# A change to a kernel

A Trainium2 kernel in raw Bass. Each change is traced through the code before it is run; then its result is given, and at the end why.

## The inputs

From the reference program:

~~~python
D_MODEL = 2048
BATCH = 1
SEQ = 256
DEPTH = 1
CHUNK = 64
NORM_EPS = 1e-6
RWKV_HEAD_DIM = 64
RWKV_HEADS = D_MODEL // RWKV_HEAD_DIM
RWKV_DECAY_LORA = 96
RWKV_AAA_LORA = 96
RWKV_GATE_LORA = 256
RWKV_GN_EPS = 64e-5
GDN_HEAD_DIM = 128
GDN_HEADS = D_MODEL // GDN_HEAD_DIM
GDN_CONV = 4
D_FF = -(-8 * D_MODEL // (3 * 256)) * 256
RWKV_SPLITS = (D_MODEL, D_MODEL, D_MODEL, RWKV_DECAY_LORA, RWKV_AAA_LORA, RWKV_GATE_LORA)
RWKV_COLS = sum(RWKV_SPLITS)
IN_SPLITS = (RWKV_COLS, 3 * D_MODEL, D_MODEL, GDN_HEADS, GDN_HEADS, D_MODEL, D_MODEL)
IN_COLS = sum(IN_SPLITS)
kernel_name = 'hybrid_rwkv7_gdn_sandwich_block'
_drawn_inputs = setup_inputs
def setup_inputs(seed: int = 0) -> dict:
    key = jax.random.key(seed)
    ks = jax.random.split(key, 26)
    L, D = DEPTH, D_MODEL
    nrm = lambda kk, shape, s: s * jax.random.normal(kk, shape, jnp.float32)
    gain = lambda kk, shape: 1.0 + nrm(kk, shape, 0.05)
    dt = jnp.exp(jax.random.uniform(ks[21], (L, GDN_HEADS), jnp.float32, math.log(1e-3), math.log(1e-1)))
    return {
        'x': nrm(ks[0], (BATCH, SEQ, D), 1.0),
        'norm_mix_pre': gain(ks[1], (L, D)),
        'norm_mix_post': gain(ks[2], (L, D)),
        'norm_ffn_pre': gain(ks[3], (L, D)),
        'norm_ffn_post': gain(ks[4], (L, D)),
        'w_in': nrm(ks[5], (L, D, IN_COLS), D ** -0.5),
        'rwkv_mix': jax.random.uniform(ks[6], (L, RWKV_COLS), jnp.float32),
        'rwkv_w0': jnp.linspace(-5.0, 1.0, D, dtype=jnp.float32)[None, :] + nrm(ks[7], (L, D), 0.1),
        'rwkv_w2': nrm(ks[8], (L, RWKV_DECAY_LORA, D), 0.1 * RWKV_DECAY_LORA ** -0.5),
        'rwkv_a0': nrm(ks[9], (L, D), 0.1),
        'rwkv_a2': nrm(ks[10], (L, RWKV_AAA_LORA, D), 0.1 * RWKV_AAA_LORA ** -0.5),
        'rwkv_g2': nrm(ks[11], (L, RWKV_GATE_LORA, D), RWKV_GATE_LORA ** -0.5),
        'rwkv_k_k': 0.85 + nrm(ks[12], (L, D), 0.05),
        'rwkv_k_a': gain(ks[13], (L, D)),
        'rwkv_r_k': nrm(ks[14], (L, RWKV_HEADS, RWKV_HEAD_DIM), 0.1),
        'rwkv_ln_w': gain(ks[15], (L, D)),
        'rwkv_ln_b': nrm(ks[16], (L, D), 0.02),
        'gdn_conv_w': nrm(ks[17], (L, GDN_CONV, 3 * D), GDN_CONV ** -0.5),
        'gdn_a_log': jnp.log(jax.random.uniform(ks[18], (L, GDN_HEADS), jnp.float32, 1.0, 16.0)),
        'gdn_dt_bias': dt + jnp.log(-jnp.expm1(-dt)),
        'gdn_norm_w': gain(ks[19], (L, GDN_HEAD_DIM)),
        'w_out': nrm(ks[20], (L, D, D), D ** -0.5),
        'ffn_w_gate': nrm(ks[22], (L, D, D_FF), D ** -0.5),
        'ffn_w_up': nrm(ks[23], (L, D, D_FF), D ** -0.5),
        'ffn_w_down': nrm(ks[24], (L, D_FF, D), D_FF ** -0.5),
    }
def setup_inputs(seed=0):
    import zlib
    import numpy as np
    out = dict(_drawn_inputs(seed))
    spreads = {}
    factors = {'rwkv_w2': 8.0, 'rwkv_k_k': 4.411, 'rwkv_ln_b': 5.102}
    for name, (base, spread) in spreads.items():
        noise = np.random.default_rng([zlib.crc32(name.encode()), seed]).standard_normal(out[name].shape)
        drawn = base * np.exp(spread * noise) if base else spread * noise
        out[name] = jnp.asarray(drawn.astype(out[name].dtype))
    for name, factor in factors.items():
        out[name] = (out[name] * factor).astype(out[name].dtype)
    return out
~~~

## The kernel

This version passes the check below. Parts that the changes do not touch are left out, as marked.

~~~python
from contextlib import ExitStack
import math
import numpy as np
import concourse.bass as bass
from concourse import mybir
F32 = mybir.dt.float32
F32R = mybir.dt.float32r
I32 = mybir.dt.int32
ALU = mybir.AluOpType
ACT = mybir.ActivationFunctionType
AX = mybir.AxisListType
P = 128
D = 2048
T = 256
NT = T // P
KC = D // P
NU = D // P
CH = 64
RH = 64
BK = 32
FF = 5632
FB = FF // 512
FKC = FF // P
LORA_W, LORA_A, LORA_G = 96, 96, 256
COL_LORA = 3 * D
COL_QKV = 3 * D + LORA_W + LORA_A + LORA_G
COL_Z = COL_QKV + 3 * D
COL_BETA = COL_Z + D
COL_GATE = COL_BETA + 32
NORM_EPS = 1e-6
GN_EPS = 64e-5
KAPPA = math.exp(-0.5)
PW = 384
QU = 24
QL = 16
LW = 480
QBUF = 4
LEAD = 2
FIRST = 18
(MIX_R, MIX_K, MIX_V, W0, A0, K_K, K_A, R_K) = range(8)
TAP = (8, 11, 16, 19)
NORM1, NORM2 = 14, 15
OMM, OKA, HW0, HA0 = 22, 25, 26, 27
NPAR = 28
class Steps:
    def __init__(self, sem, names):
        self.sem, self.names, self.n, self.next = sem, list(names), len(names), 0
        assert len(set(names)) == len(names)
    def at(self, name):
        assert self.names[self.next] == name, (name, self.names[self.next])
        self.next = (self.next + 1) % self.n
        return 1
    def after(self, name, unit=0, lag=0):
        return unit * self.n + (self.names.index(name) + 1 - lag * self.n)
    def step(self, name, ins):
        ins.then_inc(self.sem, self.at(name))
def rsqrt_names(tag):
    return [f"{tag}{i}" for i in range(11)]
def rsqrt(nc, dve, done, tag, unit, y, v, t, lag=0):
    names = iter(rsqrt_names(tag))
    def step(ins):
        name = next(names)
        done.step(name, ins)
        dve.wait_ge(done.sem, done.after(name, unit, lag))
    step(nc.vector.tensor_scalar(y.bitcast(I32), v.bitcast(I32), -0.5, 1597463007.0, ALU.mult, ALU.add))
    step(nc.vector.tensor_scalar(v, v, -0.5, None, ALU.mult))
    for _ in range(3):
        step(nc.vector.tensor_tensor(t, y, y, ALU.mult))
        step(nc.vector.tensor_tensor(t, t, v, ALU.mult))
        step(nc.vector.scalar_tensor_tensor(y, t, 1.5, y, ALU.add, ALU.mult))
def build(nc, a, out):
    with ExitStack() as ctx:
        def sb(name, shape, dt=F32, c=ctx):
            return c.enter_context(nc.sbuf_tensor(name, shape, dt))
        def sem(name):
            return ctx.enter_context(nc.semaphore(name))
        ps = ctx.enter_context(nc.psum_tensor("ps", [P, 8, 512], F32))
# ... lines 78 to 90 left out
        hi_ready, lo_ready = sem("hi_ready"), sem("lo_ready")
# ... lines 92 to 97 left out
        def mb(name, shape, dt=F32):
            return sb(name, shape, dt, mix_ctx)
        raw = [mb(f"raw{i}", [P, 8, PW]) for i in range(3)]
        pu = mb("pu", [P, NT, 3 * PW])
        hi = [mb(f"hi{i}", [P, 2, PW], F32R) for i in range(QBUF)]
        lo = [mb(f"lo{i}", [P, 2, PW], F32R) for i in range(QBUF)]
        tlw = mb("tlw", [LORA_W, T])
        tla = mb("tla", [LORA_A, T])
        tlg = mb("tlg", [P, 2, T])
        bg = mb("bg", [P, NT, 2, NU])
        up_masks = mb("up_masks", [P, 2, P])
        strict_up = up_masks[:, 0, :]
        cum_up = up_masks[:, 1, :]
        strict_lo = mb("strict_lo", [P, P])
        fold2 = mb("fold2", [P, 2, CH])
        lev = mb("lev", [P, 5, BK])
        eye = mb("eye", [P, BK])
        ones = mb("ones", [P, 1])
        halves = mb("halves", [P, 1])
        headsel = mb("headsel", [P, 2])
        eps4 = mb("eps4", [P, 4])
        st_scale = mb("st_scale", [P, 6])
        st_eps = mb("st_eps", [P, 6])
        restart = mb("restart", [P, T])
        gnw = mb("gnw", [P, P])
        def columns(j, u):
            if j == 0:
                return [u * P, D + u * P, 2 * D + u * P]
            if j == 1:
                return [COL_QKV + u * P, COL_QKV + D + u * P, COL_QKV + 2 * D + u * P]
            return [COL_Z + u * P, COL_GATE + u * P, COL_GATE + D + u * P]
        def load_unit_weights(sp, u):
            for i in range(6):
                j, half = i // 2, i % 2
                fill = 4 + i
                sp.wait_ge(lo_ready, 24 * u + (4 * fill - 8))
                for seg, col in enumerate(columns(j, u)):
                    sp.dma_start(raw[fill % 3][:, :, seg * P:(seg + 1) * P],
                                 w_in3[:, 8 * half:8 * half + 8, bass.ds(col, P)]
                                 ).then_inc(weights_in[fill % 3], 16)
        def count(u, q):
            return q if u is None else QU * u + (QL + q)
        def raw_quantum(u, q):
            if u is None:
                return raw[(q // 4) % 3][:].rearrange("p a b -> p (a b)")[:, LW * (q % 4):LW * (q % 4) + LW]
            return raw[(q // 4 + 1) % 3][:, 2 * (q % 4):2 * (q % 4) + 2, :]
        def split_of(tiles_, u, q):
            if u is None:
                return tiles_[q % QBUF][:].rearrange("p a b -> p (a b)")[:, 0:LW]
            return tiles_[q % QBUF][:]
        def split_hi(act, u, q):
            fill = q // 4 + (0 if u is None else 4)
            arrived = 48 * (fill // 3 + 1)
            act.wait_ge(weights_in[fill % 3], arrived if u is None else 96 * u + arrived)
            if not (u is None and q < QBUF):
                act.wait_ge(quantum_done, count(u, q + 1 - QBUF))
            nc.scalar.activation(split_of(hi, u, q), raw_quantum(u, q), ACT.Copy).then_inc(hi_ready, 1)
        def split_lo(dve, u, q):
            dve.wait_ge(hi_ready, count(u, q + 1))
            nc.vector.tensor_tensor(split_of(lo, u, q), raw_quantum(u, q),
                                    split_of(hi, u, q).bitcast(F32), ALU.subtract).then_inc(lo_ready, 1)
        def product(o, kc, t, high, low):
            xs = slice(t * P, (t + 1) * P)
            nc.tensor.matmul(o, xh[:, kc, xs], high, start=kc == 0, stop=False)
            nc.tensor.matmul(o, xh[:, kc, xs], low, start=False, stop=False)
            return nc.tensor.matmul(o, xl[:, kc, xs], high, start=False, stop=kc == KC - 1)
        def project(pe, u, q):
            j = q // 8
            if q % 8 == 0 and not (isinstance(u, int) and u + j == 0):
                pe.wait_ge(pass_out, 3 * u + (2 + j))
            pe.wait_ge(lo_ready, count(u, q + 1))
            for k in range(2):
                for t in range(NT):
                    last = product(ps[:, 6 + t, 0:PW], 2 * (q % 8) + k, t, hi[q % QBUF][:, k, :], lo[q % QBUF][:, k, :])
            last.then_inc(quantum_done, 1)
        def project_lora(pe, q):
            pe.wait_ge(lo_ready, count(None, q + 1))
            for t in range(NT):
                last = product(ps[:, 4 + t, 0:LW], q, t, split_of(hi, None, q), split_of(lo, None, q))
            last.then_inc(quantum_done, 1)
        def take_out(act, u, j):
            act.wait_ge(quantum_done, count(u, 8 * (j + 1)))
            for t in range(NT):
                last = nc.scalar.activation(pu[:, t, (j % 3) * PW:(j % 3 + 1) * PW], ps[:, 6 + t, 0:PW], ACT.Copy)
            last.then_inc(pass_out, 1)
        def pass_columns(u, j):
            return 3 * u + (3 + j)
        G8 = range(KC // 2)
        pre_dve = Steps(sem("pre_dve"), ["par", "var0"] + rsqrt_names("rs0_") + ["xs0", "var1"] + rsqrt_names("rs1_") + ["xs1"]
                        + [f"lo{g}" for g in G8]
                        + ["omm", "oka", "hw0", "ha0", "lomm0", "lomm1", "lomm2", "lomm3", "gnw"]
                        + ["shift0", "shift1", "shift2", "shift3", "tlg", "beta", "y", "ymax", "yabs", "sp", "g"])
        pre_act = Steps(sem("pre_act"), ["ss0", "ss1"] + [f"hi{g}" for g in G8]
                        + ["un0", "un1", "un2", "un3", "tlw", "tla", "tlg", "beta", "alog", "exp", "ln"])
        pre_pe = Steps(sem("pre_pe"), ["par"] + [f"x{g}" for g in G8] + ["lora"])
        def transpose_x_pe(pe, done, src, read_out, groups=G8):
            for g in groups:
                if g >= 4:
                    pe.wait_ge(read_out.sem, read_out.after(f"lo{g - 4}"))
                for k in range(2):
                    for t in range(NT):
                        last = nc.tensor.transpose(ps[:, g % 4, k * T + t * P:k * T + (t + 1) * P],
                                                   src[:, t, (2 * g + k) * P:(2 * g + k + 1) * P], ident[:])
                done.step(f"x{g}", last)
        def transpose_x_act(act, done, turned, weight, groups=G8):
            for g in groups:
                act.wait_ge(turned.sem, turned.after(f"x{g}"))
                for k in range(2):
                    kc = 2 * g + k
                    last = nc.scalar.activation(xh[:, kc, :], ps[:, g % 4, k * T:(k + 1) * T], ACT.Copy,
                                                scale=par[:, weight, kc:kc + 1])
                done.step(f"hi{g}", last)
        def transpose_x_dve(dve, done, high, weight, groups=G8):
            for g in groups:
                dve.wait_ge(high.sem, high.after(f"hi{g}"))
                for k in range(2):
                    kc = 2 * g + k
                    last = nc.vector.scalar_tensor_tensor(
                        xl[:, kc, :], ps[:, g % 4, k * T:(k + 1) * T], par[:, weight, kc:kc + 1],
                        xh[:, kc, :].bitcast(F32), ALU.mult, ALU.subtract)
                done.step(f"lo{g}", last)
        w2s = mb("w2s", [LORA_W, P])
        a2s = mb("a2s", [LORA_A, P])
# ... lines 221 to 223 left out
        def load_lora(eng, u):
            eng.dma_start(w2s[:], a["rwkv_w2"][0][:, bass.ds(u * P, P)]).then_inc(lora_in, 16)
            eng.dma_start(a2s[:], a["rwkv_a2"][0][:, bass.ds(u * P, P)]).then_inc(lora_in, 16)
        def load_gate(eng, u):
            g2 = a["rwkv_g2"][0].rearrange("(k p) n -> p k n", p=P)
            eng.dma_start(g2s[:], g2[:, :, bass.ds(u * P, P)]).then_inc(gate_in, 16)
        def load_lnw(eng, u):
            eng.dma_start(lnw[:], a["rwkv_ln_w"][0][bass.ds(u * P, P)].partition_broadcast(P)).then_inc(lnw_in, 16)
        def load_lnb(eng, u):
            eng.dma_start(lnb[:], a["rwkv_ln_b"][0][bass.ds(u * P, P)].partition_broadcast(P)).then_inc(lnb_in, 16)
        N_SMALL = 7
        N_ROWS = 14
        with ExitStack() as c1:
            def tb(name, shape, dt=F32):
                return sb(name, shape, dt, c1)
            xt = tb("xt", [P, NT, D])
            junk = tb("junk", [P, D])
# ... lines 241 to 254 left out
            def rows(v):
                return v.rearrange("(u p) -> u p", p=P)
            mix = a["rwkv_mix"][0]
            with nc.Block() as block:
                @block.sync
                def _(sp):
                    for t in range(NT):
                        sp.dma_start(xt[:, t, :], a["x"][0][t * P:(t + 1) * P, :]).then_inc(x_in[t], 16)
                    for fill in range(4):
                        if fill >= 3:
                            sp.wait_ge(lo_ready, 4 * fill - 8)
                        for at, col, n in ((0, COL_LORA, 224), (224, COL_LORA + 224, 224), (448, COL_BETA, 32)):
                            to = raw[fill % 3][:].rearrange("p a b -> p (a b)")[:, 0:4 * LW]
                            sp.dma_start(to.rearrange("p (k n) -> p k n", k=4)[:, :, at:at + n],
                                         w_in3[:, 4 * fill:4 * fill + 4, col:col + n]
                                         ).then_inc(weights_in[fill % 3], 16)
                    load_unit_weights(sp, 0)
                @block.gpsimd
                def _(pool):
                    made = [0]
                    def chain(ins):
                        made[0] += 1
                        ins.then_inc(masks_made, 1)
                        pool.wait_ge(masks_made, made[0])
                    def keep(tile, pattern, base, cm, op=ALU.is_ge, fill=0.0):
                        chain(nc.gpsimd.affine_select(out=tile, in_=tile, compare_op=op, fill=fill, base=base,
                                                      pattern=pattern, channel_multiplier=cm))
                    def chunks(tile):
                        return tile.rearrange("p (b j) -> p b j", j=CH)
                    chain(nc.gpsimd.memset(ident[:], 0.0))
                    keep(ident[:], [[-1, P]], 0, 1, ALU.not_equal, 1.0)
# ... lines 286 to 293 left out
                    def fold(dst, tile):
                        chain(nc.gpsimd.tensor_tensor(dst, tile[:, 0:BK], tile[:, BK:2 * BK], ALU.add))
                        for q in (2, 3):
                            chain(nc.gpsimd.tensor_tensor(dst, dst, tile[:, BK * q:BK * q + BK], ALU.add))
# ... lines 298 to 303 left out
                        keep(v[:, :, 0, :], [[-2 * m, nb], [0, m]], -m, 1)
                        keep(v[:, :, 0, :], [[2 * m, nb], [0, m]], 2 * m - 1, -1)
                        fold(lev[:, i, :], wide)
                    fold(eye[:], ident)
                    chain(nc.gpsimd.memset(ones[:], 1.0))
                    chain(nc.gpsimd.memset(halves[:], 0.5))
                    chain(nc.gpsimd.memset(headsel[:], 1.0))
                    keep(headsel[:, 0:1], [[0, 1]], RH - 1, -1)
                    keep(headsel[:, 1:2], [[0, 1]], -RH, 1)
                    chain(nc.gpsimd.memset(restart[:], 1.0))
                    chain(nc.gpsimd.memset(restart[:].rearrange("p (c j) -> p c j", j=CH)[:, :, 0:1], 0.0))
                    nc.gpsimd.memset(eps4[:, 0:2], 1e-6)
                    nc.gpsimd.memset(eps4[:, 2:4], 4e-6)
                    nc.gpsimd.memset(st_scale[:, 0:4], 1.0 / RH)
                    nc.gpsimd.memset(st_scale[:, 4:6], 1.0 / P)
                    nc.gpsimd.memset(st_eps[:, 0:4], GN_EPS)
                    nc.gpsimd.memset(st_eps[:, 4:6], NORM_EPS)
                @block.scalar
                def _(act):
                    A, D_, Pe = pre_act, pre_dve, pre_pe
                    vecs = [mix[0:D], mix[D:2 * D], mix[2 * D:3 * D], a["rwkv_w0"][0], a["rwkv_a0"][0],
                            a["rwkv_k_k"][0], a["rwkv_k_a"][0], a["rwkv_r_k"][0].rearrange("h n -> (h n)")]
                    act.dma_start(prow[1][96:112, :], rows(a["norm_mix_pre"][0])).then_inc(rows_in, 16)
                    act.dma_start(prow[1][112:128, :], rows(a["norm_ffn_pre"][0])).then_inc(rows_in, 16)
                    conv = a["gdn_conv_w"][0]
                    for i in range(2):
                        act.dma_start(prow[1][48 * i:48 * i + 48, :], rows(conv[i])).then_inc(rows_in, 16)
                        act.dma_start(prow[2][48 * i:48 * i + 48, :], rows(conv[2 + i])).then_inc(rows_in, 16)
                    for i, v in enumerate(vecs):
                        act.dma_start(prow[0][16 * i:16 * i + 16, :], rows(v)).then_inc(rows_in, 16)
                    for t in range(NT):
                        act.wait_ge(x_in[t], 16)
                        if t:
                            act.wait_ge(A.sem, A.after("ss0"))
                        A.step(f"ss{t}", nc.scalar.activation(junk[:], xt[:, t, :], ACT.Square,
                                                              accum_out=ss[:, t:t + 1]))
                    for q in range(QBUF):
                        split_hi(act, None, q)
                    transpose_x_act(act, A, Pe, NORM1)
                    split_hi(act, None, QBUF)
                    with nc.allow_non_contiguous_dma(reason="a few hundred single values"):
                        for i, (c0, n) in enumerate(lora_cols):
                            act.dma_start(lmix[0:n, i:i + 1],
                                          mix[3 * D + c0:3 * D + c0 + n].rearrange("(p a) -> p a", a=1)
                                          ).then_inc(small_in, 16)
                    act.dma_start(alog[:], a["gdn_a_log"][0].partition_broadcast(P)).then_inc(small_in, 16)
                    act.dma_start(dtb[:], a["gdn_dt_bias"][0].partition_broadcast(P)).then_inc(small_in, 16)
                    act.dma_start(gnw[:], a["gdn_norm_w"][0].partition_broadcast(P)).then_inc(small_in, 16)
                    for q in range(5, QL):
                        split_hi(act, None, q)
                    load_lora(act, 0)
                    load_gate(act, 0)
                    load_lnw(act, 0)
                    load_lnb(act, 0)
                    for q in range(2):
                        split_hi(act, 0, q)
                    act.wait_ge(quantum_done, QL)
                    for t in range(NT):
                        nc.scalar.activation(lp[:, t, :], ps[:, 4 + t, 0:LW], ACT.Copy).then_inc(pass_out, 1)
                    for q in range(2, 6):
                        split_hi(act, 0, q)
                    act.wait_ge(Pe.sem, Pe.after("lora"))
                    act.wait_ge(D_.sem, D_.after("lomm3"))
                    for i, (_, n) in enumerate(lora_cols):
                        A.step(f"un{i}", nc.scalar.activation(
                            lf[0:n, i, :], ps[0:n, i // 2, (i % 2) * T:(i % 2 + 1) * T], ACT.Copy,
                            scale=lomm[0:n, i:i + 1]))
                    split_hi(act, 0, 6)
                    act.wait_ge(D_.sem, D_.after("shift3"))
                    A.step("tlw", nc.scalar.activation(tlw[:], lf[0:LORA_W, 0, :], ACT.Tanh))
                    A.step("tla", nc.scalar.activation(tla[:], lf[0:LORA_A, 1, :], ACT.Copy))
                    A.step("tlg", nc.scalar.activation(tlg[:], lf[:, 2:4, :], ACT.Tanh, scale=0.5))
                    act.wait_ge(pass_out, 2)
                    A.step("beta", nc.scalar.activation(bg[:, :, 0, :], lp[:, :, 448:464], ACT.Tanh, scale=0.5))
                    A.step("alog", nc.scalar.activation(alog[:], alog[:], ACT.Exp))
                    for q in range(7, 10):
                        split_hi(act, 0, q)
                    take_out(act, 0, 0)
                    act.wait_ge(D_.sem, D_.after("yabs"))
                    A.step("exp", nc.scalar.activation(sp1[:], sp1[:], ACT.Exp))
                    act.wait_ge(A.sem, A.after("exp"))
                    A.step("ln", nc.scalar.activation(sp1[:], sp1[:], ACT.Ln, bias=1.0))
                    for q in range(10, FIRST + LEAD):
                        split_hi(act, 0, q)
                        if q == 17:
                            take_out(act, 0, 1)
                @block.vector
                def _(dve):
                    A, D_, Pe = pre_act, pre_dve, pre_pe
                    def step(name, ins):
                        D_.step(name, ins)
                        dve.wait_ge(D_.sem, D_.after(name))
                    dve.wait_ge(Pe.sem, Pe.after("par"))
                    step("par", nc.vector.tensor_copy(par2[:, 0:352], ps[:, 7, 0:352]))
                    for t in range(NT):
# ... lines 399 to 401 left out
                        rsqrt(nc, dve, D_, f"rs{t}_", 0, rx[:, one], ss[:, one], rt[:, one])
                        D_.step(f"xs{t}", nc.vector.tensor_scalar(xt[:, t, :], xt[:, t, :], rx[:, one], None, ALU.mult))
                    split_lo(dve, None, 0)
                    transpose_x_dve(dve, D_, A, NORM1)
                    for q in range(1, 6):
                        split_lo(dve, None, q)
                    for q in (6, 7, 8):
                        split_lo(dve, None, q)
                    for name, src, dst, num, f0, f1 in (("omm", MIX_R, OMM, 3, -1.0, 1.0), ("oka", K_A, OKA, 1, -1.0, 1.0),
                                                        ("hw0", W0, HW0, 1, 0.5, 0.0), ("ha0", A0, HA0, 1, 0.5, 0.0)):
                        step(name, nc.vector.tensor_scalar(par[:, dst:dst + num, :], par[:, src:src + num, :], f0, f1,
                                                           ALU.mult, ALU.add))
                    for q in (9, 10, 11):
                        split_lo(dve, None, q)
                    dve.wait_ge(small_in, 16 * N_SMALL)
                    for i, (_, n) in enumerate(lora_cols):
                        step(f"lomm{i}", nc.vector.tensor_scalar(lomm[0:n, i:i + 1], lmix[0:n, i:i + 1], -1.0, 1.0,
                                                                 ALU.mult, ALU.add))
                    step("gnw", nc.vector.tensor_scalar(gnw[:], gnw[:], 0.25, None, ALU.mult))
                    for q in range(12, QL):
                        split_lo(dve, None, q)
                    for q in range(6):
                        split_lo(dve, 0, q)
# ... lines 425 to 442 left out
                    step("g", nc.vector.scalar_tensor_tensor(
                        bg[:, :, 1, :], sp2[:], -1.0, alog[:].unsqueeze(1).to_broadcast([P, NT, NU]),
                        ALU.mult, ALU.mult))
                    for q in range(11, FIRST + LEAD):
                        split_lo(dve, 0, q)
                @block.tensor
                def _(pe):
# ... lines 450 to 456 left out
                    transpose_x_pe(pe, Pe, xt, D_)
                    for q in range(QL):
                        pe.wait_ge(D_.sem, D_.after(f"lo{q // 2}"))
                        project_lora(pe, q)
                    for q in range(4):
# ... lines 462 to 471 left out
        with ExitStack() as c2:
            def tb(name, shape, dt=F32):
                return sb(name, shape, dt, c2)
            up = tb("up", [P, NPAR])
            ub = tb("ub", [P, NT, 2])
# ... lines 477 to 536 left out
            LV = range(5)
            clear = (sv, xt_)
            QUADS = [slice(BK * q, BK * q + BK) for q in range(P // BK)]
            HALF = [slice(CH * h, CH * h + CH) for h in range(2)]
            CN = range(T // CH)
# ... lines 542 to 563 left out
            E, A, V, G = (Steps(m, names) for m, names in zip(front_sem, (pe_names, act_names, dve_names, pool_names)))
            EB, AB, VB, GB = (Steps(m, names) for m, names in
                              zip(back_sem, (pe_back, act_back, dve_back, ["on", "onw", "ogb"])))
            def wait(eng, steps, name, u, lag=0):
                eng.wait_ge(steps.sem, steps.after(name, u, lag))
            def cols(t):
                return slice(t * P, (t + 1) * P)
            def ccols(c):
                return slice(c * CH, (c + 1) * CH)
            def half(tile, m, odd):
                return tile.rearrange("p a (b e j) -> p a b e j", e=2, j=m)[:, :, :, odd, :]
            def half1(tile, m, odd):
                return tile.rearrange("p (b e j) -> p b e j", e=2, j=m)[:, :, odd, :]
            def mm(o, l, r, start=True, stop=True):
                return nc.tensor.matmul(o, l, r, start=start, stop=stop, skip_group_check=True)
            def chunk_pe(pe, u, lag, k, c):
                def after(steps, name):
                    wait(pe, steps, name, u, lag)
                t, b = c // 2, c % 2
                rb, ro = HALF[b], HALF[1 - b]
                if k == 1:
                    if c == 0:
                        after(A, "xf1")
                        after(V, "tk1")
                        after(G, "uv1")
                    else:
                        after(VB, f"sg{c - 1}")
                    for h, hp in enumerate(HALF):
                        last = mm(ps[hp, 4, 0:CH], sl[:, c, h, 0, :], sv[:, c, h, :])
                    EB.step(f"r{c}", last)
                    if c > 0:
                        after(AB, f"o{c - 1}")
                        mm(ps[ro, 3, 0:P], gq[:, t, 2 if b else 1, :], sg[:], stop=False)
                        EB.step(f"S{c}", mm(ps[rb, 5, 0:P], gq[:, t, 3 if b else 0, :], sg[:]))
                elif k == 2:
                    after(AB, f"r{c}")
# ... lines 600 to 604 left out
                    EB.step(f"u{c}", last)
                    EB.step(f"vn{c}", mm(ps[rb, 5, P:2 * P], xt_[rb, 4 + t, :], rhg[rb, :] if c else vb[rb, 0, :]))
                else:
                    after(AB, f"ub{c}")
                    after(VB, f"vn{c}")
# ... lines 610 to 623 left out
            def gate_pe(pe, u, lag):
                pe.wait_ge(gate_in, 16 * u + (16 - 16 * lag))
                wait(pe, AB, "yb3", u, lag)
                for t in range(NT):
                    for k in range(2):
                        last = mm(ps[:, 5, T + t * P:T + (t + 1) * P], tlg[:, k, cols(t)], g2s[:, k, :], start=k == 0, stop=k == 1)
                EB.step("gate", last)
            def turn_pe(pe, u, lag):
                wait(pe, VB, "mix", u, lag)
                for t in range(NT):
                    last = nc.tensor.transpose(ps[:, 4, cols(t)], yy[:, t, :], ident[:])
                EB.step("mT", last)
            def mix_pe(pe, u, prev, more):
                q_at = [FIRST]
                after_y, after_x = (1, 2, 1, 0, 1), (1, 1, 1, 1, 2)
                def fill(n):
                    for _ in range(n):
                        if more or q_at[0] < QU:
                            project(pe, u, q_at[0])
                            q_at[0] += 1
                def chunk(k, c):
                    if prev:
                        chunk_pe(pe, u, 1, k, c)
                def after(steps, name):
                    wait(pe, steps, name, u)
                pe.wait_ge(pass_out, pass_columns(u, 1))
                if prev:
                    wait(pe, V, "tk1", u, 1)
                for name, todo in (("tr1", ((1, 0, 2 * P), (1, T, PW + 2 * P))), ("tr2", ((0, 0, 0), (0, T, P))),
                                   ("tr3", ((2, 0, PW), (2, T, PW + P)))):
                    if prev and name == "tr3":
                        wait(pe, A, "xf1", u, 1)
# ... lines 656 to 737 left out
                for c in CN:
                    b = c % 2
                    last = mm(ps[HALF[b], 5, (c // 2) * P:(c // 2 + 1) * P], kn[:, ccols(c)],
                              gq[:, c // 2, 3:6:2, :] if b else gq[:, c // 2, 0:5:4, :])
                E.step("g", last)
                fill(2)
                for i in LV:
                    m = 2 << i
                    after(V, f"x{i - 1}" if i else "xi")
                    if i == 0:
                        after(A, "bt")
                    pe.sem_inc(tiles, 1)
                    if i < 4:
                        for p in range(6):
                            for k, q in enumerate(QUADS):
                                last = mm(ps[q, 2, 16 * p:16 * p + 16], tr[q, p, 0, QUADS[k % 2]], half1(xi[q, p, :], m, 0))
                    else:
                        for p in range(6):
                            for even, odd in (QUADS[0:2], QUADS[2:4]):
# ... lines 757 to 759 left out
                    if i < 4:
                        after(V, f"a{i - 1}" if i else "xs")
                        after(V, f"y{i}")
                        pe.sem_inc(tiles, 1)
                        for p in range(6):
                            for q in QUADS:
                                last = mm(ps[q, 2, T + 16 * p:T + 16 * p + 16], xs[q, p, :], yc[q, p, :])
                    else:
                        after(V, "a3")
                        after(A, "yw")
# ... lines 770 to 778 left out
            def finish_pe(pe, u):
                wait(pe, AB, "mT", u, 1)
                for c in CN:
                    for k in (1, 2, 3):
                        chunk_pe(pe, u, 0, k, c)
                gate_pe(pe, u, 0)
                turn_pe(pe, u, 0)
            def chunk_act(act, u, lag, k, c):
                t, b = c // 2, c % 2
                rb, ro = HALF[b], HALF[1 - b]
                def fn(name, o, i, **kw):
                    AB.step(name, nc.scalar.activation(o, i, ACT.Copy, **kw))
# ... lines 791 to 796 left out
                elif k == 2:
                    wait(act, EB, f"u{c}", u, lag)
                    for h, hp in enumerate(HALF):
                        fn(f"u{'ab'[h]}{c}", uv[hp, c, h, :], ps[hp, 4, CH:2 * CH], scale=-1.0)
                else:
                    wait(act, EB, f"y{c}", u, lag)
                    for h, hp in enumerate(HALF):
# ... lines 804 to 806 left out
            def squares_act(act, u, lag):
                wait(act, VB, "yc", u, lag)
                AB.step("ysq", nc.scalar.activation(sqo[:, 0, :], yy[:].rearrange("p a b -> p (a b)"), ACT.Square))
                wait(act, AB, "o3", u, lag)
                AB.step("osq", nc.scalar.activation(sqo[:, 1, :], oo[:].rearrange("p a b -> p (a b)"), ACT.Square))
            def turn_act(act, u, lag):
                wait(act, EB, "mT", u, lag)
                at = bass.ds(u - lag, 1)
                AB.step("mT", nc.scalar.activation(mixT[:, at, :], ps[:, 4:5, 0:T], ACT.Copy))
            def mix_act(act, u, prev, more):
                q_at = [FIRST + LEAD]
                before_y, before_x = (1, 1, 3, 0, 0), (0, 0, 2, 0, 2)
                def fill(n):
                    for _ in range(n):
                        if more or q_at[0] < QU:
                            split_hi(act, u, q_at[0])
                            q_at[0] += 1
                def chunk(k, c):
                    if prev:
                        chunk_act(act, u, 1, k, c)
                def after(steps, name):
                    wait(act, steps, name, u)
                def fn(name, o, i, f=ACT.Copy, **kw):
                    A.step(name, nc.scalar.activation(o, i, f, **kw))
# ... lines 831 to 899 left out
                for t in range(NT):
                    fn(f"vb{t}", vb[:, t, :], ps[:, 4, T + t * P:T + (t + 1) * P], scale=uh[:, t:t + 1])
                fn("gates", thg, pu[:, :, 2 * PW:3 * PW], ACT.Tanh, scale=0.5)
                if prev:
                    wait(act, EB, "gate", u, 1)
# ... lines 905 to 929 left out
                if more:
                    after(G, "bvb")
                    load_lnb(act, u + 1)
                assert not more or q_at[0] == FIRST + QU + LEAD, q_at[0]
            def finish_act(act, u):
                for c in CN:
                    for k in (1, 2, 3):
                        chunk_act(act, u, 0, k, c)
                squares_act(act, u, 0)
                turn_act(act, u, 0)
            def tt_v(steps, name, o, x, y, op=ALU.mult):
                steps.step(name, nc.vector.tensor_tensor(o, x, y, op))
            def ts_v(steps, name, o, x, s1, s2, op0, op1=ALU.bypass):
                if s2 is None:
                    steps.step(name, nc.vector.tensor_scalar(o, x, s1, None, op0))
                else:
                    steps.step(name, nc.vector.tensor_scalar(o, x, s1, s2, op0, op1))
            def stv_v(steps, name, o, x, s, y, op0=ALU.mult, op1=ALU.add):
                steps.step(name, nc.vector.scalar_tensor_tensor(o, x, s, y, op0, op1))
            def chunk_dve(dve, u, lag, k, c):
                t, b = c // 2, c % 2
                rb = HALF[b]
                def after(steps, name):
                    wait(dve, steps, name, u, lag)
# ... lines 954 to 960 left out
                elif c < 3:
# ... lines 962 to 964 left out
                    for h, hp in enumerate(HALF):
                        o = ps[hp, 4, 2 * CH:3 * CH]
                        if c == 0:
                            ts_v(VB, f"s{'ab'[h]}0", sv[hp, 1, h, :], o, wlast[hp, 0:1], None, ALU.mult)
                        else:
                            stv_v(VB, f"s{'ab'[h]}{c}", sv[hp, c + 1, h, :], o, wlast[hp, c:c + 1], stw[hp, :])
# ... lines 971 to 975 left out
                def after(steps, name):
                    wait(dve, steps, name, u, lag)
                def done(name):
                    after(VB, name)
                def tt(*x):
                    tt_v(VB, *x)
# ... lines 982 to 1021 left out
                def fill(n):
                    for _ in range(n):
                        if more or q_at[0] < QU:
                            split_lo(dve, u, q_at[0])
                            q_at[0] += 1
                def chunk(k, c):
                    if prev:
                        chunk_dve(dve, u, 1, k, c)
                def output(part):
                    if prev:
                        output_dve(dve, u, 1, part)
                def after(steps, name):
                    wait(dve, steps, name, u)
                def done(name):
                    after(V, name)
                def tt(*x):
                    tt_v(V, *x)
                def ts(*x):
                    ts_v(V, *x)
                def stv(*x):
                    stv_v(V, *x)
                def shift(i, x, bank, at):
                    stv(f"s{x}", rkv[:, i, 1:T], ps[:, bank, at:at + T - 1], up[:, MIX_R + i:MIX_R + i + 1], rkv[:, i, 1:T])
                def conv(j, i, x, bank, at):
                    d = 3 - j
                    if j:
                        done(f"c{j - 1}{x}")
                    stv(f"c{j}{x}", qkv[:, i, d:T], ps[:, bank, at:at + T - d], up[:, TAP[j] + i:TAP[j] + i + 1], qkv[:, i, d:T])
# ... lines 1050 to 1137 left out
                def masked(name, to, h, rows):
                    tt(name, to, ps[rows, h, :].rearrange("p (c a j) -> p c a j", a=2, j=CH),
                       fold2[rows, :, :].unsqueeze(1).to_broadcast([CH, T // CH, 2, CH]))
# ... lines 1141 to 1163 left out
                    def compact(at):
                        return ps[:, 2, at:at + 6 * 16].rearrange("p (a b j) -> p a b j", a=6, j=m)
# ... lines 1166 to 1186 left out
            def finish_dve(dve, u):
                for c in CN:
                    for k in (1, 2, 3):
                        chunk_dve(dve, u, 0, k, c)
                for part in range(4):
                    output_dve(dve, u, 0, part)
            def tt_g(steps, name, o, x, y, op=ALU.mult):
                steps.step(name, nc.gpsimd.tensor_tensor(o, x, y, op))
            def output_pool(pool, u, lag):
                wait(pool, VB, "r10", u, lag)
                tt_g(GB, "on", oo[:], oo[:], rs[:, 4:6].unsqueeze(2).to_broadcast([P, NT, P]))
                wait(pool, GB, "on", u, lag)
                tt_g(GB, "onw", oo[:], oo[:], gnw[:].unsqueeze(1).to_broadcast([P, NT, P]))
                wait(pool, GB, "onw", u, lag)
                tt_g(GB, "ogb", oo[:], oo[:], gb[:])
            def mix_pool(pool, u, prev):
                def after(steps, name):
                    wait(pool, steps, name, u)
                def tt(*x):
                    tt_g(G, *x)
# ... lines 1207 to 1239 left out
                def _(sp):
                    for u in range(1, NU):
                        load_unit_weights(sp, u)
                @block.gpsimd
                def _(pool):
                    for tile in clear:
                        nc.gpsimd.memset(tile[:], 0.0)
                    mix_pool(pool, 0, False)
                    for u in range(1, NU):
                        mix_pool(pool, u, True)
                    output_pool(pool, NU - 1, 0)
                @block.scalar
                def _(act):
                    mix_act(act, 0, False, True)
                    for u in range(1, NU - 1):
                        mix_act(act, u, True, True)
                    mix_act(act, NU - 1, True, False)
                    finish_act(act, NU - 1)
                @block.vector
                def _(dve):
                    mix_dve(dve, 0, False, True)
                    for u in range(1, NU - 1):
                        mix_dve(dve, u, True, True)
                    mix_dve(dve, NU - 1, True, False)
                    finish_dve(dve, NU - 1)
                @block.tensor
                def _(pe):
                    mix_pe(pe, 0, False, True)
                    for u in range(1, NU - 1):
                        mix_pe(pe, u, True, True)
                    mix_pe(pe, NU - 1, True, False)
                    finish_pe(pe, NU - 1)
        mix_ctx.close()
        CB = 512
        NB = D // CB
# ... lines 1275 to 1284 left out
            def __init__(self, tag):
                self.landed = [sem(f"{tag}_in{i}") for i in range(4)]
                self.hi, self.lo, self.used = sem(f"{tag}_hi"), sem(f"{tag}_lo"), sem(f"{tag}_used")
        def stage_hi(act, s, n, src):
            if not (isinstance(n, int) and n < 2):
                act.wait_ge(s.used, n - 1)
            nc.scalar.activation(whi[s.par][:], src, ACT.Copy).then_inc(s.hi, 1)
            s.par ^= 1
        def stage_lo(dve, s, n, src):
            dve.wait_ge(s.hi, n + 1)
            nc.vector.tensor_tensor(wlo[s.par][:], src, whi[s.par][:].bitcast(F32), ALU.subtract).then_inc(s.lo, 1)
            s.par ^= 1
        def stage_mm(pe, s, n, left_hi, left_lo, o, first, last):
            pe.wait_ge(s.lo, n + 1)
            for k in range(2):
                for t in range(NT):
# ... lines 1301 to 1311 left out
        def post_norm_act(act, A, junk, used, n):
            act.wait_ge(used, n)
            for t in range(NT):
                for b in range(NB):
                    if t + b:
                        act.wait_ge(A.sem, A.after(f"sq{t * NB + b - 1}"))
                    A.step(f"sq{t * NB + b}", nc.scalar.activation(junk, ps[:, 2 * b + t, :], ACT.Square,
                                                                   accum_out=ssy[:, t, b:b + 1]))
        def post_norm_dve(dve, A, V, y, base, dst):
            def done(name):
                dve.wait_ge(V.sem, V.after(name))
# ... lines 1323 to 1336 left out
        with ExitStack() as c3:
# ... lines 1338 to 1340 left out
            S = Stream("out")
            x1_in, row_in = sem("x1_in"), sem("row_in")
            A = Steps(sem("out_act"), ["xh"] + post_act + ["ss0", "ss1", "xs0", "xs1"] + [f"hi{g}" for g in G8])
            V = Steps(sem("out_dve"), ["xl"] + post_dve + ["v2"] + rsqrt_names("q") + [f"lo{g}" for g in G8])
            E = Steps(sem("out_pe"), [f"x{g}" for g in G8])
            w3 = a["w_out"][0].rearrange("(kc p) n -> p kc n", p=P)
            QB = KC // 2
            def quantum(q):
                return wr[:, (q // 2) % 4, 2 * (q % 2):2 * (q % 2) + 2, :]
            with nc.Block() as block:
                @block.sync
                def _(sp):
                    def load(b, i):
                        sp.dma_start(wr[:, i, :, :], w3[:, 4 * i:4 * i + 4, bass.ds(b * CB, CB)]
                                     ).then_inc(S.landed[i], 16)
                    for i in range(4):
                        load(0, i)
                    sp.dma_start(x1[:], a["x"][0].rearrange("(t p) n -> p t n", p=P)).then_inc(x1_in, 16)
                    sp.dma_start(row[:], a["norm_mix_post"][0].partition_broadcast(P)).then_inc(row_in, 16)
                    with sp.Fori(1, NB) as b:
                        for i in range(4):
                            sp.wait_ge(S.lo, b * QB + 2 * i + 2 - QB)
                            load(b, i)
                @block.scalar
# ... lines 1365 to 1367 left out
                    def block_hi(b):
                        for q in range(QB):
                            if q % 2 == 0:
                                act.wait_ge(S.landed[q // 2], b * 16 + 16)
                            stage_hi(act, S, b * QB + q, quantum(q))
# ... lines 1373 to 1392 left out
                    def block_lo(b):
                        for q in range(QB):
                            stage_lo(dve, S, b * QB + q, quantum(q))
# ... lines 1396 to 1406 left out
                def _(pe):
                    S.par = 0
                    pe.wait_ge(V.sem, V.after("xl"))
                    with pe.Fori(0, NB) as b:
                        for q in range(QB):
                            stage_mm(pe, S, b * QB + q, xh[:, 2 * q:2 * q + 2, :], xl[:, 2 * q:2 * q + 2, :],
                                     lambda t: ps[:, bass.ds(b * NT + t, 1), :], q == 0, q == QB - 1)
                    pe.wait_ge(A.sem, A.after("xs1"))
                    transpose_x_pe(pe, E, y1, V)
# ... lines 1416 to 1422 left out
        S = Stream("ffn")
# ... lines 1424 to 1428 left out
        A = Steps(sem("ffn_act"), post_act)
        V = Steps(sem("ffn_dve"), post_dve)
# ... lines 1431 to 1433 left out
        QF = 2 * (KC // 2)
        QD = QF * FB
        JD = FKC // 2
        def quantum(q):
            return wr[:, (q // 2) % 4, 2 * (q % 2):2 * (q % 2) + 2, :]
        def down_quantum(s, b):
            return wr[:, 2 * s:2 * s + 2, :, :].rearrange("p k a c -> p k (a c)")[:, :, b * CB:(b + 1) * CB]
        with nc.Block() as block:
            @block.sync
            def _(sp):
                def load(jb, f, first):
                    if not (first and f < 4):
                        sp.wait_ge(S.lo, jb * QF + 2 * f - 6)
                    w = wg if f < 4 else wu
                    kc = 4 * (f % 4)
                    sp.dma_start(wr[:, f % 4, :, :], w[:, kc:kc + 4, bass.ds(jb * CB, CB)]
                                 ).then_inc(S.landed[f % 4], 16)
# ... lines 1451 to 1456 left out
                def load_down(j, s, split):
                    sp.wait_ge(S.lo, split)
                    src = wd[j] if isinstance(j, int) else wd[bass.ds(j, 1)].rearrange("o p k n -> p (o k) n")
                    sp.dma_start(wr[:, 2 * s:2 * s + 2, :, :].rearrange("p k a c -> p k (a c)"), src
                                 ).then_inc(down_in[s], 16)
# ... lines 1462 to 1472 left out
                def store(jb):
                    act.wait_ge(turned, jb + 1)
                    nc.scalar.activation(hidT[:, bass.ds(jb * 4, 4), :],
                                         ps[:, 4:6, :].rearrange("p a (k c) -> p (a k) c", c=T), ACT.Copy
                                         ).then_inc(stored, 1)
                def block_act(jb, first):
                    for q in range(QF):
                        if q % 2 == 0:
                            act.wait_ge(S.landed[(q // 2) % 4], jb * 32 + 16 * (q // 8 + 1))
                        stage_hi(act, S, jb * QF + q, quantum(q))
                        if q == 3 and not first:
                            store(jb - 1)
                        if q == 9:
                            act.wait_ge(S.used, jb * QF + QF // 2)
                            nc.scalar.activation(tg_[:], ps[:, 0:2, :], ACT.Tanh, scale=0.5).then_inc(tanh_done, 1)
# ... lines 1488 to 1491 left out
                def down_act(j, s, n, landed):
                    if not isinstance(j, int):
                        act.wait_ge(S.used, n - NB)
                    nc.scalar.activation(hh[s][:], hidT[:, bass.ds(j * 2, 2), :], ACT.Copy).then_inc(left_hi, 1)
                    act.wait_ge(down_in[s], landed)
                    for b in range(NB):
                        stage_hi(act, S, n + b, down_quantum(s, b))
# ... lines 1499 to 1508 left out
                def hidden(jb):
                    dve.wait_ge(S.used, jb * QF + QF)
                    nc.vector.scalar_tensor_tensor(hid[:], gg[:], 0.5, ps[:, 2:4, :], ALU.mult, ALU.mult
                                                   ).then_inc(hidden_done, 1)
                def block_dve(jb, first):
                    for q in range(QF):
                        stage_lo(dve, S, jb * QF + q, quantum(q))
                        if q == 1 and not first:
                            dve.wait_ge(gate_done, jb)
                            hidden(jb - 1)
                        if q == 9:
                            dve.wait_ge(tanh_done, jb + 1)
                            nc.vector.scalar_tensor_tensor(gg[:], tg_[:], 1.0, ps[:, 0:2, :], ALU.add, ALU.mult
                                                           ).then_inc(gate_done, 1)
# ... lines 1523 to 1527 left out
                def down_dve(j, s, n):
                    dve.wait_ge(left_hi, j + 1)
                    nc.vector.tensor_tensor(hl[s][:], hidT[:, bass.ds(j * 2, 2), :], hh[s][:].bitcast(F32),
                                            ALU.subtract).then_inc(left_lo, 1)
                    for b in range(NB):
                        stage_lo(dve, S, n + b, down_quantum(s, b))
# ... lines 1534 to 1543 left out
                def turn(jb):
                    pe.wait_ge(hidden_done, jb + 1)
                    for k in range(4):
                        for t in range(NT):
                            c0 = (k % 2) * T + t * P
                            last = nc.tensor.transpose(ps[:, 4 + k // 2, c0:c0 + P], hid[:, t, k * P:(k + 1) * P],
                                                       ident[:])
                    last.then_inc(turned, 1)
                def block_pe(jb, first):
                    for q in range(QF):
                        g = q // (QF // 2)
                        if q == 0 and not first:
                            pe.wait_ge(gate_done, jb)
                        if q == 2 and not first:
                            turn(jb - 1)
                        kc = 2 * (q % (QF // 2))
                        stage_mm(pe, S, jb * QF + q, xh[:, kc:kc + 2, :], xl[:, kc:kc + 2, :],
                                 lambda t: ps[:, 2 * g + t, :], kc == 0, kc == KC - 2)
# ... lines 1562 to 1566 left out
                def down_pe(j, s, n, first, last):
                    pe.wait_ge(left_lo, j + 1)
                    for b in range(NB):
                        stage_mm(pe, S, n + b, hh[s][:], hl[s][:], lambda t: ps[:, 2 * b + t, :], first, last)
# ... lines 1571 to 1575 left out
_INS = ["x", "norm_mix_pre", "norm_mix_post", "norm_ffn_pre", "norm_ffn_post", "w_in", "rwkv_mix", "rwkv_w0",
        "rwkv_w2", "rwkv_a0", "rwkv_a2", "rwkv_g2", "rwkv_k_k", "rwkv_k_a", "rwkv_r_k", "rwkv_ln_w", "rwkv_ln_b",
        "gdn_conv_w", "gdn_a_log", "gdn_dt_bias", "gdn_norm_w", "w_out", "ffn_w_gate", "ffn_w_up", "ffn_w_down"]
def kernel(**inputs):
# ... lines 1580 to 1583 left out
    for name in _INS:
        v = np.ascontiguousarray(inputs[name])
        arrays[f"in_{name}"] = v
        aps[name] = nc.dram_tensor(f"in_{name}", v.shape, mybir.dt.from_np(v.dtype), kind="ExternalInput").ap()
    out = nc.dram_tensor("out_x", (1, T, D), F32, kind="ExternalOutput").ap()
# ... lines 1589 to 1592 left out
~~~

## The check

Each version is built for the chip and then run in the instruction-level simulator with its race detector on. The run must end, and the outputs must be finite and agree with the reference within bounds. A version can fail by a data race, a semaphore race, a deadlock, NaN or inf, wrong values, a read of memory that it has not written, or a refusal by the build. The simulator fills memory that was never written with NaN and refuses most reads of bytes that still belong to an earlier tile.

## Change 1, to the kernel above

~~~diff
--- before.py
+++ after.py
@@ -34,8 +34,8 @@
 QU = 24
 QL = 16
 LW = 480
-QBUF = 4
-LEAD = 2
+QBUF = 6
+LEAD = 3
 FIRST = 18
 (MIX_R, MIX_K, MIX_V, W0, A0, K_K, K_A, R_K) = range(8)
 TAP = (8, 11, 16, 19)
@@ -141,10 +141,12 @@
             if u is None:
                 return raw[(q // 4) % 3][:].rearrange("p a b -> p (a b)")[:, LW * (q % 4):LW * (q % 4) + LW]
             return raw[(q // 4 + 1) % 3][:, 2 * (q % 4):2 * (q % 4) + 2, :]
+        def held(u, q):
+            return (q if u is None else QL + q) % QBUF
         def split_of(tiles_, u, q):
             if u is None:
-                return tiles_[q % QBUF][:].rearrange("p a b -> p (a b)")[:, 0:LW]
-            return tiles_[q % QBUF][:]
+                return tiles_[held(u, q)][:].rearrange("p a b -> p (a b)")[:, 0:LW]
+            return tiles_[held(u, q)][:]
         def split_hi(act, u, q):
             fill = q // 4 + (0 if u is None else 4)
             arrived = 48 * (fill // 3 + 1)
@@ -168,7 +170,7 @@
             pe.wait_ge(lo_ready, count(u, q + 1))
             for k in range(2):
                 for t in range(NT):
-                    last = product(ps[:, 6 + t, 0:PW], 2 * (q % 8) + k, t, hi[q % QBUF][:, k, :], lo[q % QBUF][:, k, :])
+                    last = product(ps[:, 6 + t, 0:PW], 2 * (q % 8) + k, t, hi[held(u, q)][:, k, :], lo[held(u, q)][:, k, :])
             last.then_inc(quantum_done, 1)
         def project_lora(pe, q):
             pe.wait_ge(lo_ready, count(None, q + 1))
~~~

### Trace

1. Diff, hunk by hunk.
 - Constants: `QBUF` 4 to 6 and `LEAD` 2 to 3. These touch the `hi` and `lo` lists, the `quantum_done` wait in `split_hi`, and every loop bound written with them.
 - New `held(u, q)`, used by `split_of`: the slot index of `hi`/`lo`.
 - `project`: the matmul operands use `hi[held(u, q)]` and `lo[held(u, q)]`.

2. Slots. Do `held` and `count` agree modulo 6? For u=None the running number is q. For a unit it is 24u+16+q, and 24u is 0 modulo 6, so the slot is (16+q)%6. Lora q=15 takes slot 3, unit 0 q=0 takes 4, q=2 takes 0. Unit 0 q=23 takes 39%6=3 and unit 1 q=0 takes 4. The sequence is continuous, also where `fill` passes q above 23. `project` and `split_of` name the same tile.

3. Slot reuse. `act.wait_ge(quantum_done, count(u, q + 1 - QBUF))` for unit 0 q=0 waits for 16+0-5=11, so quanta 0..10 are done. The new quantum is 16 and the old owner of slot 4 is quantum 10. A middle case, unit 3 q=20, is running number 108: the wait is 103, and owner 102 is finished. That guard fits six buffers.

4. LEAD. The first block's ACT loop is `range(10, FIRST + LEAD)`, up to q=20, and DVE's is `range(11, FIRST + LEAD)`, also up to 20. `mix_act` resumes at 21. ACT at q=20 needs `quantum_done` at 16+15=31, within the 34 quanta before `FIRST`=18. Its weights are fill 9, loaded by `load_unit_weights(sp, 0)` after `lo_ready` 28. The printed assertion `q_at[0] == FIRST + QU + LEAD` shifts with its start. DVE's start value in `mix_dve` is in a left-out line.

5. Where else does `QBUF` bound a loop? The first ACT block reads `for q in range(QBUF): split_hi(act, None, q)`, then `transpose_x_act`, then `split_hi(act, None, QBUF)`, then `for q in range(5, QL): split_hi(act, None, q)`. With 4 the list was 0..3, 4, 5..15: sixteen quanta. With 6 it is 0..5, 6, then 5, 6, 7..15: eighteen calls. The literal 5 was not changed, so quanta 5 and 6 are split twice.

6. Do the duplicates have guards? The second `split_hi(act, None, 5)` is under `u is None and q < QBUF`, so it has no `quantum_done` wait. Its weights wait, `weights_in[1]` at 48, was already met. It writes `hi[5]`. DVE reads `hi[5]` in `split_lo(dve, None, 5)` after `hi_ready` reaches 6, which the first copy supplies. PE reads `hi[5]` in `project_lora(pe, 5)` after `lo_ready` 6. The only preceding ACT wait is that of quantum 6, `quantum_done` at 1. That orders quantum 0's matmuls before the rewrite, but neither read of quantum 5. Equal bytes do not supply an order. The second quantum 6 likewise writes `hi[0]` with only `quantum_done` at 1, not its own completion at 7.

7. Counts. `hi_ready` is 7 after the first quantum 6, then 8 and 9 from the duplicates. Quantum 7 makes it 10. DVE's `split_lo(dve, None, 7)` waits for `hi_ready` 8 and quantum 8 waits for 9. Both waits can be met before `hi[1]` and `hi[2]` have received the new quanta. DVE then reads `hi[1]` while ACT may be writing it, and may subtract an old high part. The offset of two persists to all later `count(u, q + 1)` waits. This is a second unordered pair, and wrong values could follow from it.

8. Raw buffers. The second quantum 5 and 6 reads use `raw[1]`. Fill 4 overwrites `raw[1]` once `lo_ready` reaches 8. Since the early `lo` steps no longer imply that the second ACT reads are over in every case, that release is weakened too: `lo_ready` 8 needs `hi_ready` 8, supplied by the duplicate 5, while the duplicate 6 may still be reading `raw[1]`.

9. Could this stop instead? All `hi_ready` waits are `wait_ge`, and surplus increments only open them earlier. `quantum_done` still counts only PE quanta, and no ACT wait in the duplicates needs a later event. No printed cycle appears. `hi_ready` is raised by ACT alone, so the surplus is a miscount by one engine rather than increments of different engines competing.

10. Space. Each extra tile is 2*384*4 = 3072 bytes per partition; four extra make 12288. The full total cannot be formed, because many tiles of the unit phase are left out. A refusal is possible but not shown. Operand types and partitions are unchanged.

11. Weighing. The duplicated rewrite of `hi[5]` lacks an order with DVE and PE reads on every schedule, and the surplus `hi_ready` then opens DVE reads early. Wrong values are a later consequence, and a space refusal is the unprovable rival. The forecast is a data race on the `hi` buffers in the first block.

Verdict before the run: it fails with a data race (chance of passing: 3 in 100).

### Result

The version failed with a data race.

~~~text
RaceCondition: Single-core race (core 0)
WRITE(hi5) without proper synchronization with prior op READ(hi5) which is DVE instruction #49, but this WRITE is only synchronized with DVE instructions through #36.
Prior Instruction I-500 : DVE TensorTensor wait:S[hi_ready]>=6 out=[dt.float32r@lo5_set:[[768, 128], [1, 480]]] in=[dt.float32@raw1_set+480:[[3072, 128], [1, 480]], dt.float32@hi5_set:[[768, 128], [1, 480]]] op=AluOpType.subtract  update:S[lo_ready]++1
Current Instruction I-283 : ACT Activation wait:S[weights_in1]>=48 out=[dt.float32r@hi5_set:[[768, 128], [1, 480]]] in=[dt.float32@raw1_set+480:[[3072, 128], [1, 480]], 0, 1, 0] func=ActivationFunctionType.Copy  update:S[hi_ready]++1
~~~

## Trying a fix

Step 6 found this fault. I-283 is ACT's duplicate of quantum 5, waiting only for `weights_in1` at 48; I-500 is `split_lo(dve, None, 5)`, reading `hi5` after `hi_ready` 6. The loop must start behind quantum `QBUF`, so each quantum is split once and `hi_ready` counts true.

~~~diff
--- before.py
+++ after.py
@@ -352,5 +352,5 @@
                     act.dma_start(dtb[:], a["gdn_dt_bias"][0].partition_broadcast(P)).then_inc(small_in, 16)
                     act.dma_start(gnw[:], a["gdn_norm_w"][0].partition_broadcast(P)).then_inc(small_in, 16)
-                    for q in range(5, QL):
+                    for q in range(QBUF + 1, QL):
                         split_hi(act, None, q)
                     load_lora(act, 0)
~~~

ACT now splits 0..5, 6, then 7..15: sixteen quanta, so `hi_ready` matches `count` again, and quantum 7 waits for `quantum_done` 2, behind the owner of `hi[1]`. The failing version was already built and running, which speaks against a space refusal. The remaining risk is a left-out line, such as DVE's start in `mix_dve`, that does not follow `LEAD` or `QBUF`; the printed waits only become looser with six slots. Chance of passing: 88 in 100.

The patched version passed the check.

The run confirms that `range(QBUF + 1, QL)` cures the fault: each quantum is split once. The patched version was not run on a chip. It keeps six buffers and `LEAD` = 3 and gives up nothing of the change; no other printed bound needs mending. The forecast's "the printed waits only become looser" is too wide: the `quantum_done` wait in `split_hi` loosens, while the `lo_ready` waits are unchanged. It guessed at left-out lines such as `mix_dve`'s start.

## Why change 1 failed

The deciding rule is the checker's, from the message: a write must be ordered after the earlier read. Before the change, the literal 5 equalled `QBUF` + 1, so nothing was split twice.

The repeated write carries the same values, so alone it is likely harmless on a chip. The surplus in `hi_ready` is not: the Trainium skill's page "Trainium Architecture — The Big Picture" says that engines synchronize only through semaphores. No run showed wrong values from it.

The trace in hindsight. The forecast was right. Step 5 decided it by unrolling the loops around the unchanged 5, and step 6 found the reported pair.

Step 6 is false in "The only preceding ACT wait is that of quantum 6": ACT also waited on `weights_in` and on `Pe` for `x0` to `x7`. Those reach DVE only as far as `lo3`, before `split_lo(dve, None, 5)`, so the finding stands.

The patched version has neither the surplus of step 7 nor the weakened raw release of step 8. Its pass also settles the space doubt of step 10, and shows that the check finds no fault in the left-out start of `mix_dve` that step 4 left open. Step 9 rested on printed lines only.

To carry over. When a buffer-count constant changes, unroll every neighbouring loop that splits one range between that constant and a literal, and count the calls and semaphore increments against the consumer's waits.
